# A change to a kernel

A Trainium2 kernel in Tile for eight cores. Each change is traced through the code before it is run; then its result is given, and at the end why.

## The inputs

From the reference program:

~~~python
D_MODEL = 1024
BATCH = 1
SEQ = 512
DEPTH = 1
GRID_W = 64
HEAD_DIM = 64
NA_HEADS = 8
NA_WIN_H = 8
NA_WIN_W = 16
GQA_HEADS = 8
GQA_KV_HEADS = 2
Q_BLOCK = 128
ROPE_THETA = 10000.0
PEER_HEADS = 8
PEER_NKEYS = 128
PEER_EXPERTS = PEER_NKEYS * PEER_NKEYS
PEER_QDIM = 256
PEER_HALF = PEER_QDIM // 2
PEER_TOPK = 16
PEER_CHUNK = 128
EPS = 1e-6
NA_WIDTH = NA_HEADS * HEAD_DIM
GQA_Q_WIDTH = GQA_HEADS * HEAD_DIM
GQA_KV_WIDTH = GQA_KV_HEADS * HEAD_DIM
IN_SPLITS = (NA_WIDTH, NA_WIDTH, NA_WIDTH, GQA_Q_WIDTH, GQA_KV_WIDTH, GQA_KV_WIDTH, D_MODEL, D_MODEL)
IN_WIDTH = sum(IN_SPLITS)
IN_SPLIT_POINTS = tuple(int(p) for p in np.cumsum(IN_SPLITS)[:-1])
kernel_name = "hybrid_natten_gqa_peer_encoder"
_drawn_inputs = setup_float32
def setup_float32(seed: int = 0) -> dict:
    key = jax.random.key(0)
    ks = jax.random.split(key, 16)
    f32 = jnp.float32
    nrm = lambda k, shape, scale: jax.random.normal(k, shape, f32) * scale
    return {
        "x": nrm(ks[0], (BATCH, SEQ, D_MODEL), 1.0),
        "norm1_g": 1.0 + nrm(ks[1], (DEPTH, D_MODEL), 0.1),
        "w_in": nrm(ks[2], (DEPTH, D_MODEL, IN_WIDTH), D_MODEL ** -0.5),
        "na_rpb": nrm(ks[3], (DEPTH, NA_HEADS, 2 * NA_WIN_H - 1, 2 * NA_WIN_W - 1), 0.5),
        "gqa_q_norm_g": 1.0 + nrm(ks[4], (DEPTH, HEAD_DIM), 0.1),
        "gqa_k_norm_g": 1.0 + nrm(ks[5], (DEPTH, HEAD_DIM), 0.1),
        "w_proj_a": nrm(ks[6], (DEPTH, NA_WIDTH, D_MODEL), NA_WIDTH ** -0.5),
        "w_proj_b": nrm(ks[7], (DEPTH, GQA_Q_WIDTH, D_MODEL), GQA_Q_WIDTH ** -0.5),
        "w_out": nrm(ks[8], (DEPTH, D_MODEL, D_MODEL), D_MODEL ** -0.5),
        "norm2_g": 1.0 + nrm(ks[9], (DEPTH, D_MODEL), 0.1),
        "peer_w_q": nrm(ks[10], (DEPTH, D_MODEL, PEER_HEADS * PEER_QDIM), D_MODEL ** -0.5),
        "peer_sub_keys": nrm(ks[11], (DEPTH, PEER_HEADS, 2, PEER_NKEYS, PEER_HALF), PEER_HALF ** -0.5),
        "peer_u": nrm(ks[12], (DEPTH, PEER_EXPERTS, D_MODEL), D_MODEL ** -0.5),
        "peer_v": nrm(ks[13], (DEPTH, PEER_EXPERTS, D_MODEL), PEER_HEADS ** -0.5),
        "norm_f_g": 1.0 + nrm(ks[14], (D_MODEL,), 0.1),
    }
def setup_float32(seed=0):
    import zlib
    import numpy as np
    out = dict(_drawn_inputs(seed))
    spreads = {}
    factors = {'gqa_q_norm_g': 4.656, 'gqa_k_norm_g': 4.395}
    for name, (base, spread) in spreads.items():
        noise = np.random.default_rng([zlib.crc32(name.encode()), seed]).standard_normal(out[name].shape)
        drawn = base * np.exp(spread * noise) if base else spread * noise
        out[name] = jnp.asarray(drawn.astype(out[name].dtype))
    for name, factor in factors.items():
        out[name] = (out[name] * factor).astype(out[name].dtype)
    return out
def setup_inputs():
    return {k: jnp.asarray(v).astype(jnp.bfloat16) for k, v in setup_float32(0).items()}
~~~

## The kernel

This version passes the check below. Parts that the changes do not touch are left out, as marked.

~~~python
import numpy as np
import ml_dtypes
from concourse import mybir
import concourse.bass as bass
from concourse.kernels.custom_comms.mesh import tile_mesh_alltoall_device, tile_mesh_allgather_device
BF = mybir.dt.bfloat16
F32 = mybir.dt.float32
U32 = mybir.dt.uint32
I32 = mybir.dt.int32
SYNC = mybir.DependencyInfo(mybir.DependencyClass.Sync, mybir.DependencyReason.DATA)
ALL = [list(range(8))]
A8 = ("core_a", "core_b", "hbm")
ACT = mybir.ActivationFunctionType
OP = mybir.AluOpType
AX = mybir.AxisListType
NEG = -1e30
EPS = 1e-6
def input_shard_spec():
    return {
        "peer_u": (None, A8, None),
        "peer_v": (None, A8, None),
        "na_rpb": (None, A8, None, None),
        "peer_w_q": (None, None, A8),
        "peer_sub_keys": (None, A8, None, None, None),
    }
def _tables():
# ... lines 27 to 34 left out
    q = np.arange(64)
    st = np.clip(q - 8, 0, 48)
    win = (q[None, :] >= st[:, None]) & (q[None, :] < st[:, None] + 16)
    msk = np.where(win, 0.0, NEG).astype(np.float32)
    msk = np.concatenate([msk, msk], 0)
    iota = np.broadcast_to(np.arange(128, dtype=np.float32), (128, 128))
    cb = np.concatenate([np.eye(128, dtype=np.float32), np.ones((128, 128), np.float32), iota, msk], 1)
    return np.ascontiguousarray(rope, dtype=np.float32), cb.astype(bf)
def kernel(tc, ins, outs):
    nc = tc.nc
    V, S, T, P = nc.vector, nc.scalar, nc.tensor, nc.gpsimd
    rope_np, cb_np = _tables()
    rope_d = nc.inline_tensor(rope_np, name="ropetab")
# ... lines 48 to 50 left out
    with (
        tc.sbuf_pool(name="sb", bufs=1) as sb,
        tc.psum_pool(name="ps", bufs=1) as ps,
        tc.tile_pool(name="dr", bufs=1, space=bass.MemoryType.DRAM) as dr,
        tc.manual_schedule(),
    ):
        esz = {BF: 2, F32: 4, U32: 4, I32: 4}
        MX = {}
# ... lines 59 to 61 left out
        def mk(name, shape, dt, reg, at=None):
            n = int(np.prod(shape[1:])) * esz[dt]
            n = (n + 31) // 32 * 32
            if at is None:
                at = cur[reg]
                cur[reg] += n
            MX[reg] = max(MX.get(reg, (0, '')), (at + n, name))
            return sb.tile(shape, dt, name=name, tag=name, offset=base[reg] + at)
        def tp(name):
            return ps.tile([128, 1024], BF, name=name, tag="tp", bufs=2)
        def mm(name):
            return ps.tile([128, 512], F32, name=name, tag="mm", bufs=6)
        def bcast(ap, shape):
            return ap.to_broadcast(shape)
        cb = mk("cb", [128, 448], BF, "k")
        ident, ones, iota, wmask = cb[:, 0:128], cb[:, 128:256], cb[:, 256:384], cb[:, 384:448]
        identf = mk("identf", [128, 128], F32, "k")
        onesf = mk("onesf", [128, 128], F32, "k")
        gro = mk("gro", [24, 128], BF, "k")
# ... lines 81 to 83 left out
        code = mk("code", [128, 80], U32, "k")
        keys = mk("keys", [128, 2, 128], BF, "k")
        KT = mk("KT", [128, 2, 128], BF, "k")
# ... lines 87 to 95 left out
        ropet = mk("ropet", [128, 2, 4, 64], F32, "a")
        gqk = mk("gqk", [128, 2, 64], BF, "a")
        ropeC = mk("ropeC", [128, 4, 2, 64], F32, "a")
        ropeS = mk("ropeS", [128, 4, 2, 64], F32, "a")
        T2 = mk("T2", [128, 14, 64], BF, "a")
        zrow = mk("zrow", [128, 128], BF, "a")
        wab = mk("wab", [128, 8, 1024], BF, "w")
        wout = mk("wout", [128, 8, 1024], BF, "w")
        un = [mk(f"un{i}", [128, 4, 1024], BF, "u") for i in range(4)]
        uT = sb.tile([128, 8, 2048], BF, name="uT", tag="uT", offset=base["t"])
        wq = mk("wq", [128, 8, 256], BF, "q")
        dum = mk("dum", [128, 8], F32, "k")
        epst = mk("epst", [128, 1], F32, "k")
        ones4 = mk("ones4", [128, 8], F32, "k")
        zd = dr.tile([15, 8192], BF, name="zd")
        xin = ins["x"][0].rearrange("(a p) d -> p a d", p=128)
        w_in = ins["w_in"][0].rearrange("(n p) c -> p n c", p=128)
        u_in = ins["peer_u"][0].rearrange("(i p) d -> p i d", p=128)
        v_in = ins["peer_v"][0].rearrange("(i p) d -> p i d", p=128)
        D = nc.sync.dma_start
        def wload(lo, n, off):
            D(out=wr[:, :, lo:lo + n], in_=w_in[:, :, bass.ds(off, n)])
        gains = [ins["norm1_g"][0], ins["norm2_g"][0], ins["norm_f_g"]]
        def gload(j):
            D(out=gro[j * 8:j * 8 + 8, :], in_=gains[j].rearrange("(n p) -> n p", p=128))
        D(out=x[:, 0, :], in_=xin[:, 0, :])
        D(out=cb[:], in_=cb_d[:, :])
        D(out=x[:, 1, :], in_=xin[:, 1, :])
# ... lines 124 to 128 left out
        wload(192, 64, kvo + 2048)
        P.memset(zrow[0:15, :], NEG)
        D(out=zrow[0:15, 48:79], in_=ins["na_rpb"][0, 0])
        wload(256, 64, kvo + 2176)
        wload(320, 64, pid * 64 + 1024)
        D(out=zd[:, :].rearrange("x (r s) -> x r s", s=128), in_=zrow[0:15, :].unsqueeze(1).to_broadcast([15, 64, 128]))
        D(out=ropet[:], in_=rope_d[:, :, :, :])
        D(out=gqk[:, 0, :], in_=ins["gqa_q_norm_g"][0:1, :].to_broadcast([128, 64]))
        D(out=gqk[:, 1, :], in_=ins["gqa_k_norm_g"][0:1, :].to_broadcast([128, 64]))
        wload(0, 64, pid * 64)
        wload(64, 64, pid * 64 + 512)
        for rr in range(2):
            D(
                out=T2[64 * rr:64 * rr + 64, :, :],
                in_=zd[1 - rr:15 - rr, 63:8191].rearrange("x (c s) -> c x s", s=127)[:, :, 0:64],
            )
        wload(384, 128, pid * 128 + 2304)
        wload(512, 128, pid * 128 + 3328)
        wo_in = ins["w_out"][0].rearrange("(n p) d -> p n d", p=128)
        D(out=wab[0:64], in_=ins["w_proj_a"][0].rearrange("(r p) d -> p r d", p=64))
        D(out=wab[64:128], in_=ins["w_proj_b"][0].rearrange("(r p) d -> p r d", p=64))
        D(out=xown[:], in_=ins["x"][0, bass.ds(pid * 64, 64), :])
        D(out=keys[:], in_=ins["peer_sub_keys"][0, 0].rearrange("p n c -> n p c"))
        D(out=wq[:], in_=ins["peer_w_q"][0].rearrange("(n p) c -> p n c", p=128))
        for j in range(2):
            D(out=wout[:, :, j * 512:(j + 1) * 512], in_=wo_in[:, :, j * 512:(j + 1) * 512])
        D(out=un[0][:], in_=u_in[:, 0:4, :])
        junk = mk("junk", [128, 512], BF, "k")
        V.memset(junk[:], 0.0)
        jn = [0]
        def warm(n):
            jn[0] += 1
            z = mm(f"warm{jn[0]}")
            for _ in range(n):
                T.matmul(z[:], lhsT=junk[:, 0:128], rhs=junk[:], start=True, stop=True)
# ... lines 164 to 186 left out
        def weave(main, fill):
            fill = list(fill)
            for m in main:
                m()
                if fill:
                    fill.pop(0)()
            for f in fill:
                f()
# ... lines 195 to 212 left out
        Rb = mk("Rb", [128, 512], F32, "a")
        for n in range(8):
            S.activation(whi[:, n, :], wr[:, n, 128:256], ACT.Copy, scale=g1f[:, n:n + 1])
        def wl(n):
            return lambda: V.scalar_tensor_tensor(wlo[:, n, :], wr[:, n, 128:256], g1f[:, n:n + 1], whi[:, n, :], OP.mult, OP.subtract)
        def xgs(n):
            return lambda: V.tensor_scalar(xgT[:, n, :], xT[:, n, :], g1f[:, n:n + 1], None, OP.mult)
# ... lines 220 to 226 left out
        CS = [128, 4, 64]
        for j in range(2):
            P.tensor_tensor(ropeC[:, :, j, :], ropet[:, 0], gqk[:, j, :].unsqueeze(1).to_broadcast(CS), OP.mult)
            gsw = gqk[:, j, :].rearrange("p (s h i) -> p s h i", s=2, h=2)
            for h in range(2):
                for s in range(2):
                    P.tensor_tensor(
                        ropeS[:, :, j, s * 32 + h * 16:s * 32 + h * 16 + 16],
                        ropet[:, 1, :, s * 32 + h * 16:s * 32 + h * 16 + 16],
                        gsw[:, s, 1 - h, :].unsqueeze(1).to_broadcast([128, 4, 16]), OP.mult)
        T2f = T2[:].rearrange("p x w -> p (x w)")
        Vt = mk("Vt", [128, 4, 128], BF, "a")
        qk32 = mk("qk32", [128, 4, 2, 64], F32, "a")
# ... lines 240 to 257 left out
                T.matmul(vps[:, ns], lhsT=xgT[:, n, ns], rhs=wr[:, n, 256:384], start=(n == 0), stop=(n == 7))
        for a in range(4):
            S.activation(Vt[:, a, :], vps[:, a * 128:(a + 1) * 128], ACT.Copy, scale=rstd[:, a:a + 1])
        qaT = mk("qaT", [64, 512], BF, "a")
        kaT = mk("kaT", [64, 512], BF, "a")
        send1 = mk("send1", [128, 8, 192], BF, "a")
        qn = mk("qn", [128, 8, 64], F32, "a", at=2048)
        t1 = mk("t1", [128, 8, 64], F32, "a", at=4096)
        t2 = mk("t2", [128, 8, 64], F32, "a", at=6144)
# ... lines 267 to 270 left out
        pq = mm("pqk")
# ... lines 272 to 295 left out
        X2 = mk("X2", [128, 4, 2, 64], BF, "a")
        X3 = mk("X3", [128, 4, 64], BF, "a")
        S.copy(X1[:, :, 0, :], r32[:, :, 0, :])
        V.tensor_copy(X2[:, :, 0, :], r32[:, :, 1, :])
        S.copy(X2[:, :, 1, :], r32[:, :, 1, :])
        V.tensor_tensor(X3[:], r32[:, :, 1, :], X2[:, :, 0, :], OP.subtract)
        V.tensor_tensor(X1[:, :, 1, :], r32[:, :, 0, :], X1[:, :, 0, :], OP.subtract)
        V.scalar_tensor_tensor(qaT[:], pq[0:64, :], 0.125, Rb[0:64, :], OP.mult, OP.mult)
        V.tensor_tensor(kaT[:], pq[64:128, :], Rb[64:128, :], OP.mult)
        X1T = mk("X1T", [128, 512], BF, "a")
        X2T = mk("X2T", [128, 512], BF, "a")
        X3T = mk("X3T", [64, 512], BF, "a")
        Pm = [mk(f"Pm{i}", [128, 4, 512], BF, "q", at=8192 + i * 4096) for i in range(2)]
        PT = [mk(f"PT{i}", [128, 4, 4, 128], BF, "a", at=8192 + i * 4096) for i in range(2)]
        nmx = mk("nmx", [128, 2, 4], F32, "k")
        nms = mk("nms", [128, 2, 4], F32, "k")
        sm = mk("sm", [128, 4, 2], F32, "k")
        yn = mk("yn", [128, 4, 128], BF, "a", at=26624)
        spt = {}
        def score(at, j):
            sp = spt[at, j] = mm(f"s{at}{j}")
            js = slice(j * 128, (j + 1) * 128)
            if at == 0:
                T.matmul(sp[:], lhsT=qaT[:, js], rhs=kaT[:], start=True, stop=False)
                T.matmul(sp[:], lhsT=ident, rhs=T2f[:, (6 - 2 * j) * 64:(14 - 2 * j) * 64], start=False, stop=True)
            else:
                T.matmul(sp[:], lhsT=X1T[:, js], rhs=X2T[:], start=True, stop=False)
                T.matmul(sp[:], lhsT=X1T[0:64, js], rhs=X3T[:], start=False, stop=True)
        def smax(at, j):
            V.tensor_reduce(nmx[:, at, j:j + 1], spt[at, j][:], AX.X, OP.max)
        def sexp(at, j):
            sc = 1.0 if at == 0 else 0.125
            V.tensor_scalar(nms[:, at, j:j + 1], nmx[:, at, j:j + 1], -sc, None, OP.mult)
            S.activation(Pm[at][:, j, :], spt[at, j][:], ACT.Exp, bias=nms[:, at, j:j + 1], scale=sc, accum_out=sm[:, j, at:at + 1])
        def ptr(at, jj, ev):
            t = tp(f"pt{at}{jj}")
            for j in range(2):
                for k in range(4):
                    T.transpose(t[:, (j * 4 + k) * 128:(j * 4 + k + 1) * 128], Pm[at][:, 2 * jj + j, k * 128:(k + 1) * 128], ident)
            ev(PT[at][:, 2 * jj:2 * jj + 2].rearrange("p j k q -> p (j k q)"), t[:])
        def av(at, py):
            for j in range(4):
                for k in range(4):
                    T.matmul(py[:, j * 64:j * 64 + 64], lhsT=PT[at][:, j, k, :], rhs=Vt[:, k, 64 - at * 64:128 - at * 64], start=(k == 0), stop=(k == 3))
        def norm_y(at, py):
            V.reciprocal(sm[:, :, at], sm[:, :, at])
            V.tensor_tensor(yn[:, :, at * 64:at * 64 + 64], py[:, 0:256].rearrange("p (j d) -> p j d", d=64),
                            sm[:, :, at:at + 1].to_broadcast([128, 4, 64]), OP.mult)
        uev = [0]
        def u_tile(i, eng):
            t = tp(f"ut{i}")
            for n in range(8):
                T.transpose(t[:, n * 128:(n + 1) * 128], un[i // 4][:, i % 4, n * 128:(n + 1) * 128], ident)
            (S.copy if eng else V.tensor_copy)(uT[:, :, i * 128:(i + 1) * 128], t[:].rearrange("p (n e) -> p n e", n=8))
        gt = [mk(f"gt{gi}", [128, 512], F32, "q", at=16384 + gi * 2048) for gi in range(2)]
        def gate_mm(gi):
            pg = mm(f"pg{gi}")
            for n in range(8):
                T.matmul(pg[:], lhsT=wr[:, n, 384 + gi * 128:512 + gi * 128], rhs=xgT[:, n, :], start=(n == 0), stop=(n == 7))
            return pg
        def gate_tanh(gi):
            S.activation(send1[:, :, 64 + gi * 64:128 + gi * 64], gt[gi][:].rearrange("p (s t) -> p s t", s=8), ACT.Tanh, scale=0.5)
        pg0 = gate_mm(0)
        gr0 = mk("gr0", [128, 512], F32, "q", at=20480)
        S.copy(gr0[:], pg0[:])
        P.tensor_tensor(gt[0][:], gr0[:], Rb[:], OP.mult)
        tx = tp("tx")
        ty = tp("ty")
        for a in range(4):
            T.transpose(tx[:, a * 128:(a + 1) * 128], X1[:, a].rearrange("p j d -> p (j d)"), ident)
        for a in range(4):
            T.transpose(tx[:, 512 + a * 128:512 + (a + 1) * 128], X2[:, a].rearrange("p j d -> p (j d)"), ident)
        for a in range(4):
            T.transpose(ty[0:64, a * 128:(a + 1) * 128], X3[:, a], ident)
        for j in range(4):
            score(0, j)
        smax(0, 0)
        smax(0, 1)
        sexp(0, 0)
        S.copy(X2T[:], tx[:, 512:1024])
        V.tensor_copy(X1T[:], tx[:, 0:512])
        V.tensor_copy(X3T[:], ty[0:64, 0:512])
        sexp(0, 1)
        smax(0, 2)
        smax(0, 3)
        sexp(0, 2)
        sexp(0, 3)
        score(1, 0)
        score(1, 1)
        smax(1, 0)
        score(1, 2)
        smax(1, 1)
        sexp(1, 0)
        sexp(1, 1)
        gate_tanh(0)
        ptr(0, 0, V.tensor_copy)
        score(1, 3)
        smax(1, 2)
        ptr(0, 1, V.tensor_copy)
        smax(1, 3)
        sexp(1, 2)
        sexp(1, 3)
        pg1 = gate_mm(1)
        ptr(1, 0, V.tensor_copy)
        ptr(1, 1, S.copy)
        V.tensor_tensor(gt[1][:], pg1[:], Rb[:], OP.mult)
        gate_tanh(1)
        py0 = mm("py0")
        av(0, py0)
        norm_y(0, py0)
        S.activation(dum[:], ones4[:], ACT.Sqrt)
        py1 = mm("py1")
        av(1, py1)
        norm_y(1, py1)
        t = tp("yt")
        for j in range(4):
            T.transpose(t[:, j * 128:(j + 1) * 128], yn[:, j, :], ident)
        sent = V.tensor_copy(send1[:, :, 0:64], t[:, 0:512].rearrange("p (s t) -> p s t", s=8))
        recv1 = mk("recv1", [128, 8, 192], BF, "a", at=4096)
        tile_mesh_alltoall_device(tc, recv1[:], send1[:], replica_groups=ALL)
        l1 = D(out=un[1][:], in_=u_in[:, 4:8, :])
        tc.add_manual_dep(l1.ins, sent.ins.name, SYNC, reason="load order")
        D(out=un[2][:], in_=u_in[:, 8:12, :])
        t = tp("xo")
        for n in range(8):
            T.transpose(t[:, n * 64:(n + 1) * 64], xown[:, n * 128:(n + 1) * 128], ident[0:64, 0:64])
        V.tensor_copy(xownT[:].rearrange("p n t -> p (n t)"), t[:, 0:512])
        t = tp("kt")
        for k in range(2):
            T.transpose(t[:, k * 128:(k + 1) * 128], keys[:, k, :], ident)
        S.copy(KT[:].rearrange("p k n -> p (k n)"), t[:, 0:256])
        for i in range(2):
            u_tile(i, i % 2)
        cur["a"] = 40960
        m1 = mk("m1", [128, 2, 256], F32, "a")
        m2 = mk("m2", [128, 2, 256], F32, "a")
        mT = mk("mT", [128, 8, 64], BF, "a")
        for h in range(2):
            pa, pb = mm(f"pa{h}"), mm(f"pb{h}")
            hs = slice(4 * h, 4 * h + 4)
            for n in range(4):
                for r in range(8):
                    for pz, lo in ((pa, 0), (pb, 64)):
                        T.matmul(pz[:, n * 64:(n + 1) * 64], lhsT=wab[lo:lo + 64, r, (4 * h + n) * 128:(4 * h + n + 1) * 128], rhs=recv1[lo:lo + 64, r, 0:64], start=(r == 0), stop=(r == 7))
            V.scalar_tensor_tensor(m1[:, h].rearrange("p (r t) -> p r t", r=4), recv1[:, hs, 64:128], 1.0, pa[:, 0:256].rearrange("p (r t) -> p r t", r=4), OP.add, OP.mult)
            V.scalar_tensor_tensor(m2[:, h].rearrange("p (r t) -> p r t", r=4), recv1[:, hs, 128:192], 1.0, pb[:, 0:256].rearrange("p (r t) -> p r t", r=4), OP.add, OP.mult)
            V.tensor_tensor(mT[:, hs].rearrange("p r t -> p (r t)"), m1[:, h], m2[:, h], OP.add)
        sqb = mk("sqb", [128, 8, 64], BF, "a")
        x1g = mk("x1g", [128, 8, 64], F32, "a")
        pss = mm("pss")
        for h in range(2):
            hs = slice(4 * h, 4 * h + 4)
# ... lines 448 to 468 left out
        tc.add_manual_dep(l2.ins, normed.ins.name, SYNC, reason="load order")
        for i in range(4, 10):
            u_tile(i, (i + 1) % 2)
        iotaF = mk("iotaF", [128, 128, 32], BF, "w", at=0)
        Aoh = mk("Aoh", [128, 128, 32], BF, "w", at=8192)
        Boh = mk("Boh", [128, 128, 32], BF, "w", at=16384)
        Aoh = [Aoh, mk("Aoh1", [128, 128, 32], BF, "q", at=24576)]
        Boh = [Boh, mk("Boh1", [128, 128, 32], BF, "w", at=24576)]
# ... lines 477 to 485 left out
        def rt(name, shape, dt):
            return mk(name, shape, dt, "a")
        a_c = cur["a"]
        cur["a"] = 24576
        rtt = {}
        for ch in range(2):
# ... lines 492 to 496 left out
        for ch in range(2):
# ... lines 498 to 506 left out
        FC = [(0, 32), (32, 16), (48, 16)]
        osend = [mk(f"osend{c}", [128, 8, 8, n], BF, "q", at=(0, 8192, 10240)[c]) for c, (_, n) in enumerate(FC)]
        pscs = {}
        def key_scores(ch):
            psc = pscs[ch] = mm(f"psc{ch}")
            for m in range(2):
                for p in range(2):
                    g = m * 2 + p
                    T.matmul(psc[:, g * 128:(g + 1) * 128], lhsT=qT[:, p, ch, m * 4:m * 4 + 4, :].rearrange("p r t -> p (r t)"), rhs=KT[:, p, :], start=True, stop=True)
        def top_keys(ch):
            d = rtt[ch]
            sc, tmp, v = d["sc"], d["tmp"], d["v16"]
            scf = sc[:].bitcast(F32)
            V.scalar_tensor_tensor(sc[:], pscs[ch][:].bitcast(U32).rearrange("p (g n) -> p g n", g=4), 0xFFFFFF80,
                                   iou[:].unsqueeze(1).to_broadcast([128, 4, 128]), OP.bitwise_and, OP.bitwise_or)
            for g in range(4):
                V.max(v[:, g, 0:8], scf[:, g, :])
            for g in range(4):
                V.match_replace(tmp[:, g, :], v[:, g, 0:8], scf[:, g, :], -3e38)
            for g in range(4):
                V.max(v[:, g, 8:16], tmp[:, g, :])
        def top_pairs(ch):
# ... lines 529 to 547 left out
            V.tensor_scalar(ab[:, :, 0, :], bu, 4, 15, OP.logical_shift_right, OP.bitwise_and)
            V.tensor_scalar(ab[:, :, 1, :], bu, 15, None, OP.bitwise_and)
            V.tensor_tensor(d["dif"][:], bs[:], bs[:, :, 0:1].to_broadcast([128, 2, 16]), OP.subtract)
            V.tensor_copy(d["abf"][:], ab[:].rearrange("p m q k -> p (m q) k"))
            S.activation(th[:], d["dif"][:], ACT.Tanh, scale=0.5)
            oh, pr = d["oh"], d["pr"]
            V.tensor_tensor(oh[:], d["abf"][:].rearrange("p g k -> p (g k)").unsqueeze(2).to_broadcast([128, 64, 16]), iota[:, 0:16].unsqueeze(1).to_broadcast([128, 64, 16]), OP.is_equal)
            V.tensor_tensor(pr[:].rearrange("p (g k) a -> p g k a", g=4), oh[:].rearrange("p (g k) a -> p g k a", g=4),
                            d["if16"][:].unsqueeze(2).to_broadcast([128, 4, 16, 16]), OP.mult)
# ... lines 557 to 562 left out
            V.tensor_reduce(d["z"][:, :, 0], th[:], AX.X, OP.add)
            V.tensor_tensor(d["ij"][:].rearrange("p g k -> p (g k)"), pr[:, :, 0], pr[:, :, 1], OP.add)
            V.reciprocal(d["z"][:, :, 0], d["z"][:, :, 0])
            V.tensor_tensor(d["gg"][:], th[:], d["z"][:].to_broadcast([128, 2, 16]), OP.mult)
        def send_idx(ch):
            d = rtt[ch]
            t = tp(f"ix{ch}")
            for q in range(3):
                for m in range(2):
                    src = d["gg"][:, m, :] if q == 2 else d["ij"][:, m * 2 + q, :]
                    T.transpose(t[0:16, (q * 2 + m) * 128:(q * 2 + m + 1) * 128], src, ident)
            V.tensor_copy(d["snd"][:], t[0:16, 0:768].rearrange("p (q s t) -> p s q t", q=3, s=8))
            tile_mesh_alltoall_device(tc, d["idx"][:].rearrange("p q t -> p (q t)"), d["snd"][:].rearrange("p s q t -> p s (q t)"), "R k S f -> S (R k) f", replica_groups=ALL)
        gs = [mk(f"gsend{c}", [128, 8, 16, 32], BF, "q", at=c * 8192) for c in range(2)]
        gr = [mk(f"grecv{c}", [128, 8, 16, 32], BF, "q", at=16384 + c * 8192) for c in range(2)]
        def onehots(ch):
            sh = [128, 128, 32]
            idx = rtt[ch]["idx"]
            V.tensor_tensor(Aoh[ch][:], iotaF[:], idx[:, 0, :].unsqueeze(1).to_broadcast(sh), OP.is_equal)
            V.tensor_tensor(Boh[ch][:], iotaF[:], idx[:, 1, :].unsqueeze(1).to_broadcast(sh), OP.is_equal)
            V.tensor_tensor(Boh[ch][:], Boh[ch][:], idx[:, 2, :].unsqueeze(1).to_broadcast(sh), OP.mult)
        def build_mm(ch, b):
            pg = mm(f"pG{ch}{b}")
            for k in range(4):
                tt = b * 4 + k
                T.matmul(pg[:, k * 128:(k + 1) * 128], lhsT=Boh[ch][:, :, tt], rhs=Aoh[ch][:, :, tt], start=True, stop=True)
            S.copy(
                gs[ch][:].rearrange("p s i t -> p (s i) t")[:, :, b * 4:(b + 1) * 4], pg[:].rearrange("p (t i) -> p i t", t=4))
        def send_g(ch):
            tile_mesh_alltoall_device(tc, gr[ch][:].rearrange("p r i t -> p r (i t)"), gs[ch][:].rearrange("p s i t -> p s (i t)"), replica_groups=ALL)
        def act_tiles(lo, hi):
            for i in range(lo, hi):
                pz = mm(f"pact{i}")
                for n in range(8):
                    T.matmul(pz[:].rearrange("p (r t) -> p r t", r=8), lhsT=uT[:, n, i * 128:(i + 1) * 128], rhs=xg[:, :, n, :], start=(n == 0), stop=(n == 7))
                S.activation(act[:, i, :], pz[:], ACT.Gelu)
# ... lines 599 to 610 left out
        def gate_act(ch):
            h = hid[ch]
            for q in range(4):
                ob = h[:, q * 4:q * 4 + 4, :]
                a_ = act[:, q * 4:q * 4 + 4, :].rearrange("p i (r t) -> p i r t", r=8)
                g_ = gr[ch][:, :, q * 4:q * 4 + 4, :].rearrange("p r i t -> p i r t")
                if ch == 0:
                    V.tensor_tensor(ob.rearrange("p i (r t) -> p i r t", r=8), a_[:, :, :, 0:32], g_, OP.mult)
                else:
                    for w in range(2):
                        V.tensor_tensor(ob[:, :, w * 128:(w + 1) * 128].rearrange("p i (r t) -> p i r t", r=8),
                                        a_[:, :, :, 32 + 16 * w:48 + 16 * w], g_[:, :, :, 16 * w:16 * w + 16], OP.mult)
        def experts(c, b, between={}):
            n = FC[c][1]
            w = 8 * n
            nb = 512 // w
            po = mm(f"po{c}{b}")
            for nn in range(nb):
                dd = b * nb + nn
                if nn in between:
                    between[nn]()
                for i in range(16):
                    rhs = hid[0][:, i, :] if c == 0 else hid[1][:, i, (c - 1) * 128:c * 128]
                    T.matmul(po[:, nn * w:(nn + 1) * w], lhsT=vt[i // 4][:, i % 4, dd * 128:(dd + 1) * 128], rhs=rhs, start=(i == 0), stop=(i == 15))
            (V.tensor_copy if b % 2 == 0 else S.copy)(
                osend[c][:, :, b * nb:(b + 1) * nb, :], po[:].rearrange("p (n s t) -> p s n t", n=nb, s=8))
        def send_o(c):
            tile_mesh_alltoall_device(tc, orv[c][:], osend[c][:].rearrange("p s n t -> p s (n t)"), replica_groups=ALL)
        def fin_sum(c):
            f = fin[c]
            off, n = FC[c]
            pr = mm(f"pred{c}")
            for r in range(8):
                T.matmul(pr[:, 0:8 * n], lhsT=ident, rhs=orv[c][:, r, :], start=(r == 0), stop=(r == 7))
            V.tensor_tensor(f["x2"][:], pr[:, 0:8 * n].rearrange("p (n t) -> p n t", n=8), x1T[:, :, off:off + n], OP.add)
            S.activation(f["sq"][:], f["x2"][:], ACT.Square)
            V.tensor_tensor(f["x2g"][:], f["x2"][:], gff.unsqueeze(2).to_broadcast([128, 8, n]), OP.mult)
        def fin_norm(c):
            f = fin[c]
            n = FC[c][1]
            p2 = mm(f"pf{c}")
            for k in range(8):
                T.matmul(p2[:, 0:n], lhsT=ones, rhs=f["sq"][:, k, :], start=(k == 0), stop=(k == 7))
            S.activation(f["rs"][:], p2[:, 0:n], ACT.Sqrt, bias=epst[:], scale=1.0 / 1024)
            V.reciprocal(f["rs"][:], f["rs"][:])
            V.tensor_tensor(f["yl"][:], f["x2g"][:], f["rs"][:].unsqueeze(1).to_broadcast([128, 8, n]), OP.mult)
        def fin_out(c):
            f = fin[c]
            t = tp(f"yt{c}")
            for n in range(8):
                if c == 0:
                    q, nn = n // 2, n % 2
                    T.transpose(t[q * 32:(q + 1) * 32, nn * 128:(nn + 1) * 128], f["yl"][:, n, :], ident, tile_position=(0, q * 32))
                else:
                    T.transpose(t[0:16, n * 128:(n + 1) * 128], f["yl"][:, n, :], ident)
            if c == 0:
                V.tensor_copy(f["ys"][:], t[:, 0:256])
            else:
                V.tensor_copy(f["ys"][:], t[0:16, :])
        def gather_out(c):
            off = FC[c][0]
            tile_mesh_allgather_device(tc, yr[c][:], fin[c]["ys"][:], "R P F -> S P R F", replica_groups=ALL)
            if c == 0:
                ov = outs[0][0].rearrange("(r c t) (q f) -> c q t r f", c=2, t=32, q=4)
                for q in range(4):
                    D(out=ov[0, q], in_=yr[0][q * 32:(q + 1) * 32])
            else:
                D(out=outs[0][0].rearrange("(r t) d -> t r d", r=8)[off:off + 16], in_=yr[c][:])
        key_scores(0)
        key_scores(1)
        top_keys(0)
        top_pairs(0)
        act_tiles(0, 1)
        u_tile(10, 1)
        act_tiles(1, 2)
        u_tile(11, 1)
        act_tiles(2, 4)
        send_idx(0)
        top_keys(1)
        top_pairs(1)
        u_tile(12, 1)
        act_tiles(4, 5)
        u_tile(13, 1)
        act_tiles(5, 6)
        u_tile(14, 1)
        act_tiles(6, 7)
        u_tile(15, 1)
        act_tiles(7, 8)
        send_idx(1)
        onehots(0)
        onehots(1)
        act_tiles(8, 11)
        for b in range(3):
            build_mm(0, b)
        act_tiles(11, 12)
# ... lines 706 to 708 left out
        for b in range(6, 8):
            build_mm(0, b)
        send_g(0)
        cur["u"] = 0
        vt = [mk(f"vt{i}", [128, 4, 1024], BF, "u") for i in range(4)]
        for i in range(4):
            D(out=vt[i][:], in_=v_in[:, 4 * i:4 * i + 4, :])
# ... lines 716 to 722 left out
        send_g(1)
        gate_act(0)
        for b in range(4):
            experts(0, b)
        send_o(0)
        gate_act(1)
        experts(1, 0)
        fin_sum(0)
        experts(1, 1, {2: lambda: fin_norm(0)})
        send_o(1)
        experts(2, 0, {1: lambda: fin_out(0)})
        gather_out(0)
        fin_sum(1)
        experts(2, 1, {1: lambda: fin_norm(1), 3: lambda: fin_out(1)})
        send_o(2)
        gather_out(1)
        fin_sum(2)
        fin_norm(2)
        fin_out(2)
        gather_out(2)
~~~

## The check

Each version is built for the chip and then run in the instruction-level simulator with its race detector on. The run must end, and the outputs must be finite and agree with the reference within bounds. A version can fail by a data race, a semaphore race, a deadlock, NaN or inf, wrong values, a read of memory that it has not written, or a refusal by the build. The simulator fills memory that was never written with NaN and refuses most reads of bytes that still belong to an earlier tile. Tile gives a tile its slot at its first write; tiles of one tag take their slots in the order in which the code first writes them, while other ready work may be reordered; a deadlock over slots is found when the kernel is built. The race detector takes semaphore waits and drains, with what follows from them, as order. Queue order serves between TensorE's matmuls and transposes, except in the row-tile case below; on another engine it does not order a compute instruction's write after an earlier compute instruction's read, whatever the distance. It also counts as data races, when nothing orders them, two engines on one PSUM bank and 32-partition quadrant, reads included; two matmuls from different row tiles of one tiling mode into one bank and quadrant; and two Pool instructions in which different Q7 cores both read or both write the same 16 partitions, the cores being counted from each operand's start partition. A wait on an engine's compute instruction covers its earlier compute instructions. Most reads of SBUF or PSUM bytes last written under another tensor's name are refused, padding included.

## Change 1, to the kernel above

~~~diff
--- before.py
+++ after.py
@@ -36,9 +36,10 @@
     st = np.clip(q - 8, 0, 48)
     win = (q[None, :] >= st[:, None]) & (q[None, :] < st[:, None] + 16)
     msk = np.where(win, 0.0, NEG).astype(np.float32)
-    msk = np.concatenate([msk, msk], 0)
+    msk = np.concatenate([msk[::-1], msk[::-1]], 0)
+    xch = np.kron(np.eye(2, dtype=np.float32), np.eye(64, dtype=np.float32)[::-1])
     iota = np.broadcast_to(np.arange(128, dtype=np.float32), (128, 128))
-    cb = np.concatenate([np.eye(128, dtype=np.float32), np.ones((128, 128), np.float32), iota, msk], 1)
+    cb = np.concatenate([np.eye(128, dtype=np.float32), np.ones((128, 128), np.float32), iota, msk, xch], 1)
     return np.ascontiguousarray(rope, dtype=np.float32), cb.astype(bf)
 def kernel(tc, ins, outs):
     nc = tc.nc
@@ -73,8 +74,8 @@
             return ps.tile([128, 512], F32, name=name, tag="mm", bufs=6)
         def bcast(ap, shape):
             return ap.to_broadcast(shape)
-        cb = mk("cb", [128, 448], BF, "k")
-        ident, ones, iota, wmask = cb[:, 0:128], cb[:, 128:256], cb[:, 256:384], cb[:, 384:448]
+        cb = mk("cb", [128, 576], BF, "k")
+        ident, ones, iota, wmask, xchg = cb[:, 0:128], cb[:, 128:256], cb[:, 256:384], cb[:, 384:448], cb[:, 448:576]
         identf = mk("identf", [128, 128], F32, "k")
         onesf = mk("onesf", [128, 128], F32, "k")
         gro = mk("gro", [24, 128], BF, "k")
@@ -107,7 +108,7 @@
         dum = mk("dum", [128, 8], F32, "k")
         epst = mk("epst", [128, 1], F32, "k")
         ones4 = mk("ones4", [128, 8], F32, "k")
-        zd = dr.tile([15, 8192], BF, name="zd")
+        zd = dr.tile([15, 128], BF, name="zd")
         xin = ins["x"][0].rearrange("(a p) d -> p a d", p=128)
         w_in = ins["w_in"][0].rearrange("(n p) c -> p n c", p=128)
         u_in = ins["peer_u"][0].rearrange("(i p) d -> p i d", p=128)
@@ -129,19 +130,17 @@
         wload(192, 64, kvo + 2048)
         P.memset(zrow[0:15, :], NEG)
         D(out=zrow[0:15, 48:79], in_=ins["na_rpb"][0, 0])
+        D(out=ropet[:], in_=rope_d[:, :, :, :])
+        for j, g in enumerate(("gqa_q_norm_g", "gqa_k_norm_g")):
+            D(out=gqk[:, j, :], in_=ins[g][0:1, :].to_broadcast([128, 64]))
+        D(out=zd[:, :], in_=zrow[0:15, :])
         wload(256, 64, kvo + 2176)
         wload(320, 64, pid * 64 + 1024)
-        D(out=zd[:, :].rearrange("x (r s) -> x r s", s=128), in_=zrow[0:15, :].unsqueeze(1).to_broadcast([15, 64, 128]))
-        D(out=ropet[:], in_=rope_d[:, :, :, :])
-        D(out=gqk[:, 0, :], in_=ins["gqa_q_norm_g"][0:1, :].to_broadcast([128, 64]))
-        D(out=gqk[:, 1, :], in_=ins["gqa_k_norm_g"][0:1, :].to_broadcast([128, 64]))
         wload(0, 64, pid * 64)
         wload(64, 64, pid * 64 + 512)
         for rr in range(2):
-            D(
-                out=T2[64 * rr:64 * rr + 64, :, :],
-                in_=zd[1 - rr:15 - rr, 63:8191].rearrange("x (c s) -> c x s", s=127)[:, :, 0:64],
-            )
+            z0 = zd[1 - rr:15 - rr, :]
+            D(out=T2[64 * rr:64 * rr + 64, :, :], in_=bass.AP(z0.tensor, z0.offset, [[1, 64], [128, 14], [1, 64]]))
         wload(384, 128, pid * 128 + 2304)
         wload(512, 128, pid * 128 + 3328)
         wo_in = ins["w_out"][0].rearrange("(n p) d -> p n d", p=128)
@@ -152,7 +151,6 @@
         D(out=wq[:], in_=ins["peer_w_q"][0].rearrange("(n p) c -> p n c", p=128))
         for j in range(2):
             D(out=wout[:, :, j * 512:(j + 1) * 512], in_=wo_in[:, :, j * 512:(j + 1) * 512])
-        D(out=un[0][:], in_=u_in[:, 0:4, :])
         junk = mk("junk", [128, 512], BF, "k")
         V.memset(junk[:], 0.0)
         jn = [0]
@@ -227,13 +225,12 @@
         CS = [128, 4, 64]
         for j in range(2):
             P.tensor_tensor(ropeC[:, :, j, :], ropet[:, 0], gqk[:, j, :].unsqueeze(1).to_broadcast(CS), OP.mult)
-            gsw = gqk[:, j, :].rearrange("p (s h i) -> p s h i", s=2, h=2)
-            for h in range(2):
-                for s in range(2):
-                    P.tensor_tensor(
-                        ropeS[:, :, j, s * 32 + h * 16:s * 32 + h * 16 + 16],
-                        ropet[:, 1, :, s * 32 + h * 16:s * 32 + h * 16 + 16],
-                        gsw[:, s, 1 - h, :].unsqueeze(1).to_broadcast([128, 4, 16]), OP.mult)
+        for h in range(2):
+            for j in range(2):
+                P.tensor_tensor(
+                    ropeS[:, :, j, :].rearrange("p a (s h i) -> p a s h i", s=2, h=2)[:, :, :, h, :],
+                    ropet[:, 1].rearrange("p a (s h i) -> p a s h i", s=2, h=2)[:, :, :, h, :],
+                    gqk[:, j, :].rearrange("p (s h i) -> p s h i", s=2, h=2)[:, :, 1 - h, :].unsqueeze(1).to_broadcast([128, 4, 2, 16]), OP.mult)
         T2f = T2[:].rearrange("p x w -> p (x w)")
         Vt = mk("Vt", [128, 4, 128], BF, "a")
         qk32 = mk("qk32", [128, 4, 2, 64], F32, "a")
@@ -258,9 +255,10 @@
                 T.matmul(vps[:, ns], lhsT=xgT[:, n, ns], rhs=wr[:, n, 256:384], start=(n == 0), stop=(n == 7))
         for a in range(4):
             S.activation(Vt[:, a, :], vps[:, a * 128:(a + 1) * 128], ACT.Copy, scale=rstd[:, a:a + 1])
-        qaT = mk("qaT", [64, 512], BF, "a")
-        kaT = mk("kaT", [64, 512], BF, "a")
-        send1 = mk("send1", [128, 8, 192], BF, "a")
+        qkaT = mk("qkaT", [128, 2, 512], BF, "a")
+        qaT, kaT = qkaT[64:128, 0, :], qkaT[64:128, 1, :]
+        sendA = mk("sendA", [128, 8, 128], BF, "a")
+        sendB = mk("sendB", [128, 8, 64], BF, "a")
         qn = mk("qn", [128, 8, 64], F32, "a", at=2048)
         t1 = mk("t1", [128, 8, 64], F32, "a", at=4096)
         t2 = mk("t2", [128, 8, 64], F32, "a", at=6144)
@@ -300,8 +298,8 @@
         S.copy(X2[:, :, 1, :], r32[:, :, 1, :])
         V.tensor_tensor(X3[:], r32[:, :, 1, :], X2[:, :, 0, :], OP.subtract)
         V.tensor_tensor(X1[:, :, 1, :], r32[:, :, 0, :], X1[:, :, 0, :], OP.subtract)
-        V.scalar_tensor_tensor(qaT[:], pq[0:64, :], 0.125, Rb[0:64, :], OP.mult, OP.mult)
-        V.tensor_tensor(kaT[:], pq[64:128, :], Rb[64:128, :], OP.mult)
+        V.scalar_tensor_tensor(qaT, pq[0:64, :], 0.125, Rb[0:64, :], OP.mult, OP.mult)
+        V.tensor_tensor(kaT, pq[64:128, :], Rb[64:128, :], OP.mult)
         X1T = mk("X1T", [128, 512], BF, "a")
         X2T = mk("X2T", [128, 512], BF, "a")
         X3T = mk("X3T", [64, 512], BF, "a")
@@ -312,15 +310,14 @@
         sm = mk("sm", [128, 4, 2], F32, "k")
         yn = mk("yn", [128, 4, 128], BF, "a", at=26624)
         spt = {}
-        def score(at, j):
-            sp = spt[at, j] = mm(f"s{at}{j}")
+        def scores(j):
+            sa, sg = mm(f"s0{j}"), mm(f"s1{j}")
+            spt[0, j], spt[1, j] = sa, sg
             js = slice(j * 128, (j + 1) * 128)
-            if at == 0:
-                T.matmul(sp[:], lhsT=qaT[:, js], rhs=kaT[:], start=True, stop=False)
-                T.matmul(sp[:], lhsT=ident, rhs=T2f[:, (6 - 2 * j) * 64:(14 - 2 * j) * 64], start=False, stop=True)
-            else:
-                T.matmul(sp[:], lhsT=X1T[:, js], rhs=X2T[:], start=True, stop=False)
-                T.matmul(sp[:], lhsT=X1T[0:64, js], rhs=X3T[:], start=False, stop=True)
+            T.matmul(sa[:], lhsT=qaT[:, js], rhs=kaT, start=True, stop=False)
+            T.matmul(sg[:], lhsT=X1T[0:64, js], rhs=X3T[:], start=True, stop=False)
+            T.matmul(sa[:], lhsT=xchg, rhs=T2f[:, (6 - 2 * j) * 64:(14 - 2 * j) * 64], start=False, stop=True)
+            T.matmul(sg[:], lhsT=X1T[:, js], rhs=X2T[:], start=False, stop=True)
         def smax(at, j):
             V.tensor_reduce(nmx[:, at, j:j + 1], spt[at, j][:], AX.X, OP.max)
         def sexp(at, j):
@@ -354,68 +351,69 @@
                 T.matmul(pg[:], lhsT=wr[:, n, 384 + gi * 128:512 + gi * 128], rhs=xgT[:, n, :], start=(n == 0), stop=(n == 7))
             return pg
         def gate_tanh(gi):
-            S.activation(send1[:, :, 64 + gi * 64:128 + gi * 64], gt[gi][:].rearrange("p (s t) -> p s t", s=8), ACT.Tanh, scale=0.5)
-        pg0 = gate_mm(0)
-        gr0 = mk("gr0", [128, 512], F32, "q", at=20480)
-        S.copy(gr0[:], pg0[:])
-        P.tensor_tensor(gt[0][:], gr0[:], Rb[:], OP.mult)
+            S.activation(sendB[:] if gi else sendA[:, :, 64:128], gt[gi][:].rearrange("p (s t) -> p s t", s=8), ACT.Tanh, scale=0.5)
         tx = tp("tx")
         ty = tp("ty")
         for a in range(4):
             T.transpose(tx[:, a * 128:(a + 1) * 128], X1[:, a].rearrange("p j d -> p (j d)"), ident)
         for a in range(4):
-            T.transpose(tx[:, 512 + a * 128:512 + (a + 1) * 128], X2[:, a].rearrange("p j d -> p (j d)"), ident)
-        for a in range(4):
-            T.transpose(ty[0:64, a * 128:(a + 1) * 128], X3[:, a], ident)
-        for j in range(4):
-            score(0, j)
+            T.transpose(ty[:, a * 128:(a + 1) * 128], X2[:, a].rearrange("p j d -> p (j d)"), ident)
+        for a in range(4):
+            T.transpose(ty[0:64, 512 + a * 128:512 + (a + 1) * 128], X3[:, a], ident)
+        V.tensor_copy(X1T[:], tx[:, 0:512])
+        S.copy(X2T[:], ty[:, 0:512])
+        S.copy(X3T[:], ty[0:64, 512:1024])
+        V.scalar_tensor_tensor(qaT, pq[0:64, :], 0.125, Rb[0:64, :], OP.mult, OP.mult)
+        V.tensor_tensor(kaT, pq[64:128, :], Rb[64:128, :], OP.mult)
+        scores(0)
+        scores(1)
         smax(0, 0)
+        smax(1, 0)
+        sexp(0, 0)
         smax(0, 1)
-        sexp(0, 0)
-        S.copy(X2T[:], tx[:, 512:1024])
-        V.tensor_copy(X1T[:], tx[:, 0:512])
-        V.tensor_copy(X3T[:], ty[0:64, 0:512])
+        sexp(1, 0)
+        smax(1, 1)
         sexp(0, 1)
+        pg0 = gate_mm(0)
+        scores(2)
         smax(0, 2)
+        sexp(1, 1)
+        smax(1, 2)
+        sexp(0, 2)
+        V.tensor_tensor(gt[0][:], pg0[:], Rb[:], OP.mult)
+        sexp(1, 2)
+        scores(3)
+        ptr(0, 0, V.tensor_copy)
         smax(0, 3)
-        sexp(0, 2)
+        smax(1, 3)
         sexp(0, 3)
-        score(1, 0)
-        score(1, 1)
-        smax(1, 0)
-        score(1, 2)
-        smax(1, 1)
-        sexp(1, 0)
-        sexp(1, 1)
+        sexp(1, 3)
+        ptr(1, 0, V.tensor_copy)
         gate_tanh(0)
-        ptr(0, 0, V.tensor_copy)
-        score(1, 3)
-        smax(1, 2)
         ptr(0, 1, V.tensor_copy)
-        smax(1, 3)
-        sexp(1, 2)
-        sexp(1, 3)
-        pg1 = gate_mm(1)
-        ptr(1, 0, V.tensor_copy)
         ptr(1, 1, S.copy)
-        V.tensor_tensor(gt[1][:], pg1[:], Rb[:], OP.mult)
-        gate_tanh(1)
         py0 = mm("py0")
         av(0, py0)
-        norm_y(0, py0)
-        S.activation(dum[:], ones4[:], ACT.Sqrt)
         py1 = mm("py1")
         av(1, py1)
+        norm_y(0, py0)
         norm_y(1, py1)
         t = tp("yt")
         for j in range(4):
             T.transpose(t[:, j * 128:(j + 1) * 128], yn[:, j, :], ident)
-        sent = V.tensor_copy(send1[:, :, 0:64], t[:, 0:512].rearrange("p (s t) -> p s t", s=8))
-        recv1 = mk("recv1", [128, 8, 192], BF, "a", at=4096)
-        tile_mesh_alltoall_device(tc, recv1[:], send1[:], replica_groups=ALL)
-        l1 = D(out=un[1][:], in_=u_in[:, 4:8, :])
+        sent = V.tensor_copy(sendA[:, :, 0:64], t[:, 0:512].rearrange("p (s t) -> p s t", s=8))
+        recvA = mk("recvA", [128, 8, 128], BF, "a", at=4096)
+        recvB = mk("recvB", [128, 8, 64], BF, "a", at=6144)
+        tile_mesh_alltoall_device(tc, recvA[:], sendA[:], replica_groups=ALL)
+        l1 = D(out=un[0][:], in_=u_in[:, 0:4, :])
         tc.add_manual_dep(l1.ins, sent.ins.name, SYNC, reason="load order")
-        D(out=un[2][:], in_=u_in[:, 8:12, :])
+        for i in range(1, 3):
+            D(out=un[i][:], in_=u_in[:, 4 * i:4 * i + 4, :])
+        pg1 = gate_mm(1)
+        V.tensor_tensor(gt[1][:], pg1[:], Rb[:], OP.mult)
+        gate_tanh(1)
+        tile_mesh_alltoall_device(tc, recvB[:], sendB[:], replica_groups=ALL)
+        S.activation(dum[:], ones4[:], ACT.Sqrt)
         t = tp("xo")
         for n in range(8):
             T.transpose(t[:, n * 64:(n + 1) * 64], xown[:, n * 128:(n + 1) * 128], ident[0:64, 0:64])
@@ -424,8 +422,7 @@
         for k in range(2):
             T.transpose(t[:, k * 128:(k + 1) * 128], keys[:, k, :], ident)
         S.copy(KT[:].rearrange("p k n -> p (k n)"), t[:, 0:256])
-        for i in range(2):
-            u_tile(i, i % 2)
+        u_tile(0, 0)
         cur["a"] = 40960
         m1 = mk("m1", [128, 2, 256], F32, "a")
         m2 = mk("m2", [128, 2, 256], F32, "a")
@@ -436,9 +433,9 @@
             for n in range(4):
                 for r in range(8):
                     for pz, lo in ((pa, 0), (pb, 64)):
-                        T.matmul(pz[:, n * 64:(n + 1) * 64], lhsT=wab[lo:lo + 64, r, (4 * h + n) * 128:(4 * h + n + 1) * 128], rhs=recv1[lo:lo + 64, r, 0:64], start=(r == 0), stop=(r == 7))
-            V.scalar_tensor_tensor(m1[:, h].rearrange("p (r t) -> p r t", r=4), recv1[:, hs, 64:128], 1.0, pa[:, 0:256].rearrange("p (r t) -> p r t", r=4), OP.add, OP.mult)
-            V.scalar_tensor_tensor(m2[:, h].rearrange("p (r t) -> p r t", r=4), recv1[:, hs, 128:192], 1.0, pb[:, 0:256].rearrange("p (r t) -> p r t", r=4), OP.add, OP.mult)
+                        T.matmul(pz[:, n * 64:(n + 1) * 64], lhsT=wab[lo:lo + 64, r, (4 * h + n) * 128:(4 * h + n + 1) * 128], rhs=recvA[lo:lo + 64, r, 0:64], start=(r == 0), stop=(r == 7))
+            V.scalar_tensor_tensor(m1[:, h].rearrange("p (r t) -> p r t", r=4), recvA[:, hs, 64:128], 1.0, pa[:, 0:256].rearrange("p (r t) -> p r t", r=4), OP.add, OP.mult)
+            V.scalar_tensor_tensor(m2[:, h].rearrange("p (r t) -> p r t", r=4), recvB[:, hs, :], 1.0, pb[:, 0:256].rearrange("p (r t) -> p r t", r=4), OP.add, OP.mult)
             V.tensor_tensor(mT[:, hs].rearrange("p r t -> p (r t)"), m1[:, h], m2[:, h], OP.add)
         sqb = mk("sqb", [128, 8, 64], BF, "a")
         x1g = mk("x1g", [128, 8, 64], F32, "a")
@@ -549,7 +546,12 @@
             V.tensor_scalar(ab[:, :, 1, :], bu, 15, None, OP.bitwise_and)
             V.tensor_tensor(d["dif"][:], bs[:], bs[:, :, 0:1].to_broadcast([128, 2, 16]), OP.subtract)
             V.tensor_copy(d["abf"][:], ab[:].rearrange("p m q k -> p (m q) k"))
-            S.activation(th[:], d["dif"][:], ACT.Tanh, scale=0.5)
+        def pairs_tanh(ch):
+            d = rtt[ch]
+            S.activation(d["th"][:], d["dif"][:], ACT.Tanh, scale=0.5)
+        def decode(ch):
+            d = rtt[ch]
+            bs, ab, th, dn = d["bs"], d["ab"], d["th"], d["dn"]
             oh, pr = d["oh"], d["pr"]
             V.tensor_tensor(oh[:], d["abf"][:].rearrange("p g k -> p (g k)").unsqueeze(2).to_broadcast([128, 64, 16]), iota[:, 0:16].unsqueeze(1).to_broadcast([128, 64, 16]), OP.is_equal)
             V.tensor_tensor(pr[:].rearrange("p (g k) a -> p g k a", g=4), oh[:].rearrange("p (g k) a -> p g k a", g=4),
@@ -564,7 +566,7 @@
             V.tensor_tensor(d["ij"][:].rearrange("p g k -> p (g k)"), pr[:, :, 0], pr[:, :, 1], OP.add)
             V.reciprocal(d["z"][:, :, 0], d["z"][:, :, 0])
             V.tensor_tensor(d["gg"][:], th[:], d["z"][:].to_broadcast([128, 2, 16]), OP.mult)
-        def send_idx(ch):
+        def idx_out(ch):
             d = rtt[ch]
             t = tp(f"ix{ch}")
             for q in range(3):
@@ -572,15 +574,17 @@
                     src = d["gg"][:, m, :] if q == 2 else d["ij"][:, m * 2 + q, :]
                     T.transpose(t[0:16, (q * 2 + m) * 128:(q * 2 + m + 1) * 128], src, ident)
             V.tensor_copy(d["snd"][:], t[0:16, 0:768].rearrange("p (q s t) -> p s q t", q=3, s=8))
+        def send_idx(ch):
+            d = rtt[ch]
             tile_mesh_alltoall_device(tc, d["idx"][:].rearrange("p q t -> p (q t)"), d["snd"][:].rearrange("p s q t -> p s (q t)"), "R k S f -> S (R k) f", replica_groups=ALL)
         gs = [mk(f"gsend{c}", [128, 8, 16, 32], BF, "q", at=c * 8192) for c in range(2)]
         gr = [mk(f"grecv{c}", [128, 8, 16, 32], BF, "q", at=16384 + c * 8192) for c in range(2)]
-        def onehots(ch):
+        def onehot_a(ch):
+            V.tensor_tensor(Aoh[ch][:], iotaF[:], rtt[ch]["idx"][:, 0, :].unsqueeze(1).to_broadcast([128, 128, 32]), OP.is_equal)
+        def onehot_b(ch):
             sh = [128, 128, 32]
-            idx = rtt[ch]["idx"]
-            V.tensor_tensor(Aoh[ch][:], iotaF[:], idx[:, 0, :].unsqueeze(1).to_broadcast(sh), OP.is_equal)
-            V.tensor_tensor(Boh[ch][:], iotaF[:], idx[:, 1, :].unsqueeze(1).to_broadcast(sh), OP.is_equal)
-            V.tensor_tensor(Boh[ch][:], Boh[ch][:], idx[:, 2, :].unsqueeze(1).to_broadcast(sh), OP.mult)
+            V.tensor_tensor(Boh[ch][:], iotaF[:], rtt[ch]["idx"][:, 1, :].unsqueeze(1).to_broadcast(sh), OP.is_equal)
+            V.tensor_tensor(Boh[ch][:], Boh[ch][:], rtt[ch]["idx"][:, 2, :].unsqueeze(1).to_broadcast(sh), OP.mult)
         def build_mm(ch, b):
             pg = mm(f"pG{ch}{b}")
             for k in range(4):
@@ -620,20 +624,17 @@
                     for w in range(2):
                         V.tensor_tensor(ob[:, :, w * 128:(w + 1) * 128].rearrange("p i (r t) -> p i r t", r=8),
                                         a_[:, :, :, 32 + 16 * w:48 + 16 * w], g_[:, :, :, 16 * w:16 * w + 16], OP.mult)
-        def experts(c, b, between={}):
+        def experts(c, lo, hi, ev, between={}):
             n = FC[c][1]
             w = 8 * n
-            nb = 512 // w
-            po = mm(f"po{c}{b}")
-            for nn in range(nb):
-                dd = b * nb + nn
-                if nn in between:
-                    between[nn]()
+            po = mm(f"po{c}{lo}")
+            for dd in range(lo, hi):
+                if dd in between:
+                    between[dd]()
                 for i in range(16):
                     rhs = hid[0][:, i, :] if c == 0 else hid[1][:, i, (c - 1) * 128:c * 128]
-                    T.matmul(po[:, nn * w:(nn + 1) * w], lhsT=vt[i // 4][:, i % 4, dd * 128:(dd + 1) * 128], rhs=rhs, start=(i == 0), stop=(i == 15))
-            (V.tensor_copy if b % 2 == 0 else S.copy)(
-                osend[c][:, :, b * nb:(b + 1) * nb, :], po[:].rearrange("p (n s t) -> p s n t", n=nb, s=8))
+                    T.matmul(po[:, (dd - lo) * w:(dd - lo + 1) * w], lhsT=vt[i // 4][:, i % 4, dd * 128:(dd + 1) * 128], rhs=rhs, start=(i == 0), stop=(i == 15))
+            ev(osend[c][:, :, lo:hi, :], po[:, 0:(hi - lo) * w].rearrange("p (n s t) -> p s n t", n=hi - lo, s=8))
         def send_o(c):
             tile_mesh_alltoall_device(tc, orv[c][:], osend[c][:].rearrange("p s n t -> p s (n t)"), replica_groups=ALL)
         def fin_sum(c):
@@ -656,17 +657,18 @@
             V.tensor_tensor(f["yl"][:], f["x2g"][:], f["rs"][:].unsqueeze(1).to_broadcast([128, 8, n]), OP.mult)
         def fin_out(c):
             f = fin[c]
-            t = tp(f"yt{c}")
-            for n in range(8):
-                if c == 0:
+            if c == 0:
+                t = tp(f"yt{c}")
+                for n in range(8):
                     q, nn = n // 2, n % 2
                     T.transpose(t[q * 32:(q + 1) * 32, nn * 128:(nn + 1) * 128], f["yl"][:, n, :], ident, tile_position=(0, q * 32))
-                else:
-                    T.transpose(t[0:16, n * 128:(n + 1) * 128], f["yl"][:, n, :], ident)
-            if c == 0:
                 V.tensor_copy(f["ys"][:], t[:, 0:256])
             else:
-                V.tensor_copy(f["ys"][:], t[0:16, :])
+                for h, ev in ((0, S.copy), (1, V.tensor_copy)):
+                    t = tp(f"yt{c}{h}")
+                    for n in range(4):
+                        T.transpose(t[0:16, n * 128:(n + 1) * 128], f["yl"][:, 4 * h + n, :], ident)
+                    ev(f["ys"][:, h * 512:(h + 1) * 512], t[0:16, 0:512])
         def gather_out(c):
             off = FC[c][0]
             tile_mesh_allgather_device(tc, yr[c][:], fin[c]["ys"][:], "R P F -> S P R F", replica_groups=ALL)
@@ -676,6 +678,7 @@
                     D(out=ov[0, q], in_=yr[0][q * 32:(q + 1) * 32])
             else:
                 D(out=outs[0][0].rearrange("(r t) d -> t r d", r=8)[off:off + 16], in_=yr[c][:])
+        VC, SC = V.tensor_copy, S.copy
         key_scores(0)
         key_scores(1)
         top_keys(0)
@@ -683,8 +686,11 @@
         act_tiles(0, 1)
         u_tile(10, 1)
         act_tiles(1, 2)
+        pairs_tanh(0)
+        decode(0)
         u_tile(11, 1)
         act_tiles(2, 4)
+        idx_out(0)
         send_idx(0)
         top_keys(1)
         top_pairs(1)
@@ -694,12 +700,15 @@
         act_tiles(5, 6)
         u_tile(14, 1)
         act_tiles(6, 7)
+        pairs_tanh(1)
+        decode(1)
         u_tile(15, 1)
-        act_tiles(7, 8)
+        onehot_a(0)
+        act_tiles(7, 9)
+        idx_out(1)
         send_idx(1)
-        onehots(0)
-        onehots(1)
-        act_tiles(8, 11)
+        onehot_b(0)
+        act_tiles(9, 11)
         for b in range(3):
             build_mm(0, b)
         act_tiles(11, 12)
@@ -709,6 +718,8 @@
         for b in range(6, 8):
             build_mm(0, b)
         send_g(0)
+        onehot_a(1)
+        onehot_b(1)
         cur["u"] = 0
         vt = [mk(f"vt{i}", [128, 4, 1024], BF, "u") for i in range(4)]
         for i in range(4):
@@ -723,20 +734,23 @@
         send_g(1)
         gate_act(0)
         for b in range(4):
-            experts(0, b)
+            experts(0, 2 * b, 2 * b + 2, (VC, SC)[b % 2])
         send_o(0)
         gate_act(1)
-        experts(1, 0)
+        experts(1, 0, 4, VC)
         fin_sum(0)
-        experts(1, 1, {2: lambda: fin_norm(0)})
+        experts(1, 4, 8, SC, {6: lambda: fin_norm(0)})
         send_o(1)
-        experts(2, 0, {1: lambda: fin_out(0)})
+        experts(2, 0, 4, VC, {1: lambda: fin_out(0)})
         gather_out(0)
         fin_sum(1)
-        experts(2, 1, {1: lambda: fin_norm(1), 3: lambda: fin_out(1)})
+        experts(2, 4, 6, SC, {5: lambda: fin_norm(1)})
+        experts(2, 6, 8, VC, {7: lambda: fin_out(1)})
         send_o(2)
         gather_out(1)
         fin_sum(2)
+        warm(2)
         fin_norm(2)
+        warm(4)
         fin_out(2)
         gather_out(2)
~~~

### Trace

1. Hunks in order.
 - `_tables`, `cb`: mask rows reversed, `xch` appended, `cb` 448 to 576 columns (256 bytes more in region k).
 - `zd` shrinks to [15, 128]; `T2` is read through a hand-built `bass.AP`; the early `un[0]` load goes.
 - `ropeS`: eight Pool products become four.
 - `qkaT` replaces `qaT`/`kaT` on partitions 64:128; `sendA`/`sendB` replace `send1`; the qaT/kaT products appear a second time.
 - `scores(j)` interleaves two banks; the attention sequence is reordered; gate 1 moves after the first exchange; `recvA`/`recvB`.
 - `un[0..2]` load after `sent`; `for i in range(2): u_tile(i, i % 2)` becomes `u_tile(0, 0)`.
 - `top_pairs`, `send_idx`, `onehots` split; `experts` takes `lo, hi, ev`; `fin_out` uses two tp tiles; `warm` calls at the tail.

2. Does the new T2 hold the same bias? The old source index 63+127c+s in rows repeating every 128 is column 63-c+s. The new AP gives column c+s with steps [1,64],[128,14],[1,64]. For c=0, s=0 it is column 0, where the old c=63 gave column 0. At c=63, s=63 it is 126, inside the 128 written. So rows are reversed within each 64-block. `xch` is two 64-row exchanges and symmetric, so `lhsT=xchg` restores the order, and the mask is reversed alike. The base row 1-rr is kept by `z0.offset`. The part of `_tables` left out does not touch this.

3. Are the ropeS operands legal? Each is partition plus [4, 2, 16]; h=0 takes gain half 1 and h=1 half 0, as before. Both operands start at partition 0 on Pool, so each Q7 core keeps its own 16 partitions. Closed.

4. Are the sends sized alike? `qkaT` is 2·512·2 = 2048 bytes, the old pair 1024+1024. `sendA` 2048 plus `sendB` 1024 equals `send1` 3072. Receives sit at 4096..6144 and 6144..7168, the old 3072-byte span. Later offsets in region a do not move.

5. Does writing qaT twice do harm? Both passes read `pq` and `Rb` and write the same values to `qkaT[64:128]`. The first `scores` follows the second pass, and Tile tracks the rewrite. `pq` keeps its mm slot until the second read. The inputs have one PSUM and one SBUF tensor, which VectorE accepts: the Trainium skill allows at most one tensor input from PSUM. Wasteful, not wrong.

6. Can `scores` clear another group's bits? `sa` starts with rows 64:128, `sg` with rows 0:64, in separate mm tiles, hence separate banks. Then `sa` takes the 128-row `xchg` product and `sg` the 128-row X1T product, each with start=False. The Trainium skill says `first_mm` clears only the bank holding its output, so two open groups in two banks are independent. Within one `scores` call the two 64-row tiles do not share a bank; the second product of each bank uses all rows, another tiling mode.

7. Do the six mm slots cycle? Order: s00, s10, s01, s11, pg0, s02, s12, s03, s13, py0, py1, pg1. The seventh, s12, needs s00, whose `sexp(0, 0)` is already written. s03 needs s10 (`sexp(1, 0)` earlier), s13 needs s01, py0 needs s11, py1 needs pg0 (the gt[0] product earlier), pg1 needs s02. Every release precedes in code. For tp, `tx` and `ty` are both evacuated before `ptr(0, 0)` takes a slot. No cycle.

8. Are moved reads still backed? `gate_mm(1)` now reads `xgT` and `wr` after PT[1], and the gt[1] product reads `Rb` after `yn`. The offsets of `xgT` and `wr` are in lines left out, so an overlap cannot be shown. It stands before `u_tile(0, 0)`, so uT's first write comes later.

9. Who writes every column of `uT`? `u_tile(i)` writes `uT[:, :, i * 128:(i + 1) * 128]`. Before, calls 0 and 1 stood in `range(2)`, 4 to 9 in `range(4, 10)`, 10 to 15 in the final sequence; 2 and 3 must lie in unchanged lines between. After, the first place runs i=0 only. Is i=1 added elsewhere? The later loop is not in the diff and still starts at 4; the added lines hold no other `u_tile`; the final sequence calls 10, 11, 12, 13, 14, 15. An unchanged hidden line could write tile 1 only if the old kernel did it twice.

10. Who reads it? `act_tiles(1, 2)` takes `lhsT=uT[:, n, 128:256]` for n=0..7. On the printed lines these bytes have no write under the name uT. That is fresh NaN memory, or bytes of an earlier tile at `base["t"]`. `act_tiles(0, 1)` has its data; i=1 does not, and i=15 does.

11. Remaining places. `decode` follows `pairs_tanh` in both chunks; part of `top_pairs` is left out. `onehot_a(1)` writes Aoh1 at q 24576, where `gr[1]` lands only with the later `send_g(1)`. `experts(0, 0, 2)` fills 2·256 = 512 columns, `experts(2, 4, 6)` 256; lo/hi cover 0..8 for each c, and the hooks at 6, 1, 5, 7 fall inside their ranges. `fin_out` covers 0..512 and 512..1024 of ys. `warm` reads `junk`, set by memset.

12. The exchange, PSUM and T2 changes close. What remains is the dropped `u_tile(1)`, met on every schedule at `act_tiles(1, 2)`. The forecast is a refused read of uT bytes that this tile never wrote; the doubt is a hidden duplicate call in the unchanged lines.

Verdict before the run: it reads memory that it has not written, or goes out of bounds (chance of passing: 24 in 100).

### Result

The version read memory that it had not written, or went out of bounds.

~~~text
concourse.bass_interp.WorkerFailure: Worker process crashed during simulation: 1 (exit code 1), 2 (exit code 1), 3 (exit code 1), 4 (exit code 1), 5 (exit code 1), 6 (exit code 1), 7 (exit code 1), 8 (exit code 1)
Worker 1 raised RuntimeError: Attempt to read data for sbuf tensor uT_136 (id: 36) accessed memory that's potentially conflicting with
- sqj_186 (line 70, id: 43)
(The other workers' errors are in this exception's `raised`, and on stderr.)
~~~

## Trying a fix

Steps 9 and 10 found this. The message's uT_136 is the uT read by act_tiles(1, 2); sqj_186 names the earlier tile still owning bytes of the unwritten tile 1. One u_tile(1, 1) must precede that read; beside u_tile(0, 0), un[0] is already required.

~~~diff
--- before.py
+++ after.py
@@ -424,4 +424,5 @@
         S.copy(KT[:].rearrange("p k n -> p (k n)"), t[:, 0:256])
         u_tile(0, 0)
+        u_tile(1, 1)
         cur["a"] = 40960
         m1 = mk("m1", [128, 2, 256], F32, "a")
~~~

Columns 128 to 255 of uT get their transposes and the ScalarE copy before any act_tiles call. The added call takes one tp slot, freed by its own copy, in the order the earlier kernel used. Tile 1 comes from un[0], which u_tile(0, 0) needs already. The remaining risk is a fault after the old stopping point, in decode, the one-hots, experts or the tail; the trace closes the printed places there, so passing is likely. Chance of passing: 87 in 100.

The patched version passed the check.

The pass, in the simulator and not on a chip, confirms that `u_tile(1, 1)` supplies the missing columns and that nothing later fails. It does not test the change's other hunks one by one. The message names neither the reading instruction nor the columns, and the placing of `sqj` is in left-out lines; that the read is the one in `act_tiles(1, 2)` rests on the printed calls and on this pass. The patch cures the fault with no order added. It gives up the shortening to one tile before the `pa`/`pb` products. A call just before `for i in range(4, 10)` would also fill the columns in time by the printed code, untested.

## Why change 1 failed

The rule that decides the case is the check's own: most reads of SBUF or PSUM bytes last written under another tensor's name are refused, and so is this matmul's read of `uT`, whatever the schedule. Before the change `for i in range(2): u_tile(i, i % 2)` kept the read in `act_tiles(1, 2)` backed.

A chip would be harmed too (not run): the refusal is the simulator's check, and without it the matmuls for expert tile 1 would multiply leftover bytes and `act[:, 1, :]` would be wrong, by the code alone.

The trace in hindsight. The forecast was right. Step 9 decided it by counting the `u_tile` calls, and step 10 carried the gap to `act_tiles(1, 2)`. Step 10 left open whether the bytes were fresh or another tile's; the message settles the second. The doubt in steps 9 and 12, a hidden duplicate call for tile 1, is settled against. Steps 2, 8, 9 and 11 leaned on left-out lines, for the rest of `_tables`, the `xgT` and `wr` offsets, tiles 2 and 3 and part of `top_pairs`. The pass of the patched version agrees with the closings of steps 2 to 7 and found no fault in what step 8 left open, in the simulator and for the version as a whole.

To carry over. When a change shortens a loop that fills a buffer slice by slice, list every remaining filling call against every slice the readers index, and look for the call that should have been re-added elsewhere.
